# A change to a kernel

A Trainium2 kernel in raw Bass. Each change is traced through the code before it is run; then its result is given, and at the end why.

## The inputs

From the reference program:

~~~python
D_MODEL = 2048
BATCH = 1
SEQ = 256
DEPTH = 1
CHUNK = 64
EPS = 1e-6
S5_GROUPS = 32
S5_GROUP_DIM = 16
S5_WIDTH = S5_GROUPS * S5_GROUP_DIM
S5_STATE = 64
S5_DT_MIN = 1e-3
S5_DT_MAX = 1e-1
HG_HEADS = 6
HG_DK = 128
HG_DV = 128
HG_KEY_WIDTH = HG_HEADS * HG_DK
HG_WIDTH = HG_HEADS * HG_DV
ML_HEADS = 4
ML_DH = 192
ML_WIDTH = ML_HEADS * ML_DH
ML_CONV = 4
MIX_WIDTH = S5_WIDTH + HG_WIDTH + ML_WIDTH
N_BRANCH = 3
FFN_DIM = 5632
FFN_CONV = 3
IN_WIDTHS = (S5_WIDTH,
             HG_KEY_WIDTH, HG_KEY_WIDTH,
             HG_WIDTH, HG_WIDTH,
             ML_WIDTH, ML_WIDTH, ML_WIDTH,
             ML_HEADS, ML_HEADS,
             N_BRANCH * D_MODEL)
IN_TOTAL = 12040
_first_inputs = first_inputs
_narrow_inputs = first_inputs
Q_BLOCK = 128
D_PLE = 256
POOL_WIDTH = D_MODEL // 2
POOL_WINDOWS = (2, 4, 8, 16)
POOL_GROUPS = len(POOL_WINDOWS)
POOL_GROUP_WIDTH = POOL_WIDTH // POOL_GROUPS
V_HEAD = 128
MLA_HEADS = (D_MODEL // 2) // V_HEAD
QK_NOPE = 128
def setup_inputs(seed=0):
    out = dict(first_inputs(seed))
    for name, value in second_inputs(seed + 1).items():
        if name != "x":
            out[name + "_2"] = value
    return out
def setup_inputs(seed=0):
    import zlib
    import numpy as np
    out = dict(_drawn_inputs(seed))
    spreads = {}
    factors = {'mix_norm_gain_2': 8.0,
     'pool_scale_2': 7.062,
     'q_lat_gain_2': 8.0,
     'kv_lat_gain_2': 8.0,
     'w_uq_2': 4.839,
     'w_ukv_2': 3.541,
     'q_norm_gain_2': 8.0,
     'k_norm_gain_2': 8.0,
     'ffn_norm_gain_2': 8.0,
     'expert_u_2': 2.759,
     'ple_norm_gain_2': 64.0,
     'p_2': 3.546,
     'w_ple_gate_2': 5.296,
     'w_ple_proj_2': 3.546}
    for name, (base, spread) in spreads.items():
        noise = np.random.default_rng([zlib.crc32(name.encode()), seed]).standard_normal(out[name].shape)
        drawn = base * np.exp(spread * noise) if base else spread * noise
        out[name] = __import__('jax').numpy.asarray(drawn.astype(out[name].dtype))
    for name, factor in factors.items():
        out[name] = (out[name] * factor).astype(out[name].dtype)
    return out
~~~

## The kernel

This version passes the check below. Parts that the changes do not touch are left out, as marked.

~~~python
from contextlib import ExitStack
import numpy as np
import concourse.bass as bass
from concourse import mybir
F32 = mybir.dt.float32
F32R = mybir.dt.float32r
I32 = mybir.dt.int32
U32 = mybir.dt.uint32
ALU = mybir.AluOpType
ACT = mybir.ActivationFunctionType
AX = mybir.AxisListType
P = 128
T = 256
D = 2048
KD = D // P
EPS = 1e-6
SLOTS = 2
# ... lines 18 to 20 left out
HG = 6
MH, MD = 4, 192
FT = 44
# ... lines 24 to 26 left out
NK = 128
# ... lines 28 to 32 left out
ROUND = 1.5 * 2 ** 23
GATES_1 = 16
# ... lines 35 to 44 stand in the diff
                  ("v", 1), ("v2", 5), ("o", 6), ("if", 1), ("ga", GATES_1 - LATE), ("ga2", LATE), ("qk", 2), ("gb", 16), ("merge", 32),
                  ("wout", 16), ("up", 2 * FT), ("down", FT), ("in2", 17), ("uq", 2), ("uqr", 1),
                  ("pool", 1), ("ukn", 2), ("ukv", 2), ("wout2", 16), ("pq", 16), ("subk", 1),
                  ("eu", NK), ("ev", NK), ("pp", 2), ("pg", 16)):
    PANELS[_name] = _n
    _n += _k
NPANELS = _n
def _runs():
    names, runs = list(PANELS) + [None], []
    for a, b in zip(names, names[1:]):
        first, end, split = PANELS[a], NPANELS if b is None else PANELS[b], a in SPLIT
# ... lines 56 to 60 left out
ML_FIRST, ML_HEADS, ML_PER_HEAD, ML_ALL = 2, 7, 3, 19 + GATES_1
def ml_panel(j):
    return PANELS["cx"] + j if j < ML_FIRST else PANELS["cx2"] + j - ML_FIRST
SPLIT = ("v2", "o", "if", "ga", "ga2", "gb", "merge", "wout", "up", "down", "in2", "wout2", "pq", "eu", "ev", "pg")
# ... lines 65 to 87 left out
CC = {}
_n = 0
for _name, _k in (("ident", P), ("ones", P), ("iota", P), ("invfreq", 1), ("perm", 64), ("lane", 1), ("pick", 7)):
    CC[_name] = _n
    _n += _k
NCONST = _n
# ... lines 94 to 101 left out
OUT = {}
# ... lines 103 to 105 left out
    OUT[_name] = _n
# ... lines 107 to 114 left out
class Count:
    def __init__(self, eng, sem):
        self.eng, self.sem, self.base, self.i, self.per, self.k = eng, sem, 0, None, 0, 0
    def value(self):
        return self.base + self.k if self.i is None else self.i * self.per + (self.base + self.k)
    def mark(self, ins):
        ins.then_inc(self.sem, 1)
        self.k += 1
    def link(self, ins):
        self.mark(ins)
        self.eng.wait_ge(self.sem, self.value())
    def enter(self, i, per):
        self.base, self.k, self.i, self.per = self.base + self.k, 0, i, per
    def leave(self, times):
        assert self.k == self.per, (self.k, self.per)
        self.base, self.k, self.i = self.base + times * self.per, 0, None
def two_blocks_kernel(nc, xT, stream, params, consts, mixc, pT, pos, outT):
    ctx = ExitStack()
    with ctx:
# ... lines 134 to 139 left out
        con = sb("con", [P, NCONST])
# ... lines 141 to 143 left out
        with nc.sbuf_tensor("parked", [P, 8192], F32) as parked:
# ... lines 145 to 149 left out
        def within(name, at, n, dt):
            with nc.sbuf_tensor("below_" + name, [P, at], F32), nc.sbuf_tensor(name, [P, n], dt) as a:
                pass
            return a
# ... lines 154 to 157 left out
        alo = within("alo", AT2 + 8192, KD * T, F32R)
        with nc.sbuf_tensor("mhl", [P, 2 * KD * T], F32R) as mhl:
# ... lines 160 to 165 stand in the diff
        ps = ctx.enter_context(nc.psum_tensor("ps", [P, 8, BANK], F32))
        gates = nc.dram_tensor("gates", (NK * P * T, 1), F32, kind="Internal").ap()
# ... lines 168 to 176 left out
        def nx(n=KD):
            return area2(12288, n * T)
# ... lines 179 to 194 left out
        ZU, ZQ, ZF, ZI, ZG, ZC, ZV, ZO, ZIF, ZGA, ZGB = 0, 4, 10, 16, 22, 28, 34, 40, 46, 47, 63
# ... lines 196 to 201 left out
        hk = zt(ZF, HG)
        hcum = area(W1, HG * T)
        hds = [area(W1 + 1536, 8 * T), zt(ZGA + 6, 8)]
# ... lines 205 to 222 left out
            return ylo_all[:, k * T:(k + n) * T]
        hn1 = zt(ZGB, KD)
# ... lines 225 to 231 stand in the diff
        sq_final = area2(AT2, KD * T)
        sq_attn = area2(AT2, KD * T)
# ... lines 234 to 237 left out
        posi = area2(at2 + 14336 + 5 * T, T, 64).bitcast(I32)
# ... lines 239 to 249 left out
        A = area3(0, NK * T)
# ... lines 251 to 274 left out
        par_in, con_in, mix_in, pos_in, p_in, out_st = (sem(s) for s in ("par_in", "con_in", "mix_in", "pos_in", "p_in", "out_st"))
# ... lines 276 to 284 left out
        tile_hi, tile_lo = sem("tile_hi"), sem("tile_lo")
# ... lines 286 to 289 left out
        panel_done = sem("panel_done")
        evac_done = sem("evac_done")
# ... lines 292 to 294 left out
        S = {k: sem(k) for k in (
            "s5_dt", "s5_mi", "s5_ma", "s5_bcopied", "s5_angle", "s5_sin", "s5_bu", "s5_state", "s5_y",
            "s5_pre", "s5_gelu", "s5_glu", "s5_sig", "ya_done",
            "hg_lbx", "hg_lbe", "hg_sig", "hg_silu", "hg_f", "hg_ln", "hg_exp", "hg_decay", "hg_eq", "hg_ek",
            "hg_sc", "hg_masked", "hg_vt", "hg_vtc", "hg_o", "hg_oc", "hg_sq", "hg_ss", "hg_ms", "hg_rt",
            "yb_done", "ml_conv", "ml_ca", "ml_qk", "ml_qkc", "ml_ax", "ml_e", "ml_e1", "ml_ln", "ml_rows",
# ... lines 301 to 309 left out
        def turn(i, per, v):
            return v if i is None else i * per + v
        def wait_landed(eng, n, q, i=None, per=0):
            eng.wait_ge(landed[4 * (n % SLOTS) + q], turn(i, 16 * per // SLOTS, 16 * (n // SLOTS + 1)))
        def high_quarter(act, n, g, i=None, per=0):
            s, before = split_index(n), split_before(n)
            wait_landed(act, n, g, i, per)
            if before is not None and g < 3:
                act.wait_ge(quarter_used, turn(i, 3 * per, 3 * (s - 1) + g + 1))
            elif before is not None:
                act.wait_ge(panel_done, turn(i, per, before + 1))
            act.activation(quarters(whi, g), quarters(ring[:, n % SLOTS, :], g), ACT.Copy).then_inc(w_hi, 1)
        def high_parts(act, n, i=None, per=0):
            for g in range(4):
                high_quarter(act, n, g, i, per)
        def rests(eng, n, i=None, per=0):
            first, done = (0, w_lo_pool) if eng is nc.gpsimd else (1, w_lo_dve)
            for g in (first, first + 2):
                eng.wait_ge(w_hi, turn(i, 4 * per, 4 * split_index(n) + g + 1))
                eng.tensor_tensor(quarters(wlo, g), quarters(ring[:, n % SLOTS, :], g), quarters(whi, g).bitcast(F32),
                                  ALU.subtract).then_inc(done, 1)
        def rests_all(eng, n, i=None, per=0):
            for g in range(4):
                eng.wait_ge(w_hi, turn(i, 4 * per, 4 * split_index(n) + g + 1))
                eng.tensor_tensor(quarters(wlo, g), quarters(ring[:, n % SLOTS, :], g), quarters(whi, g).bitcast(F32),
                                  ALU.subtract).then_inc((w_lo_pool, w_lo_dve)[g % 2], 1)
        def rests_three(pool, n):
            for g in range(3):
                pool.wait_ge(w_hi, 4 * split_index(n) + g + 1)
                if g == 1:
                    pool.wait_ge(w_lo_dve, 2 * split_index(n))
                pool.tensor_tensor(quarters(wlo, g), quarters(ring[:, n % SLOTS, :], g), quarters(whi, g).bitcast(F32),
                                   ALU.subtract).then_inc((w_lo_pool, w_lo_dve)[g % 2], 1)
# ... lines 343 to 347 left out
        def rests_loop(eng, n, count):
            turns = count // 4 if count >= 8 else 0
            if turns:
                with eng.Fori(0, turns) as i:
                    for j in range(4):
                        rests(eng, n + j, i, 4)
            for j in range(4 * turns, count):
                rests(eng, n + j)
        def parts_of(name):
            return {"merged": (mhi, mlo), "y": (ahi, alo)}.get(name, (xhi, xlo))
        def x_high(act, name, q, src, i=None):
            c = slice(4 * q * T, 4 * (q + 1) * T) if i is None else bass.ds(i * (4 * T), 4 * T)
            act.activation(parts_of(name)[0][:, c], src[:, c], ACT.Copy).then_inc(x_hi, 1)
        def tile(m, i):
            return slice(m * T, (m + 1) * T) if i is None else bass.ds(i * (4 * T) + m * T, T)
# ... lines 363 to 375 left out
        def fold(eng, r, sq, q, ready=True):
            if ready:
                eng.wait_ge(rms_sq, 4 * r + q + 1)
            done = folded_dve if eng is nc.vector else folded_pool
            c, first = slice(4 * q * T, 4 * (q + 1) * T), sq[:, 0:4 * T]
            eng.tensor_tensor(first, first, sq[:, c], ALU.add).then_inc(done, 1)
            eng.wait_ge(done, FOLD[r] + q)
        def rest_one(eng, n, g):
            eng.wait_ge(w_hi, 4 * split_index(n) + g + 1)
            eng.tensor_tensor(quarters(wlo, g), quarters(ring[:, n % SLOTS, :], g), quarters(whi, g).bitcast(F32),
                              ALU.subtract).then_inc((w_lo_pool, w_lo_dve)[g % 2], 1)
        def x_rest(eng, name, src, q):
            c = slice(4 * q * T, 4 * (q + 1) * T)
            hi, lo = parts_of(name)
# ... lines 390 to 394 left out
        def _(sp):
# ... lines 396 to 415 left out
            for first, end, split in RUNS:
                first, end = first + SLOTS, min(end + SLOTS, NPANELS)
                turns = (end - first) // 2 if end - first >= 4 else 0
# ... lines 419 to 430 left out
        def _(pe):
# ... lines 432 to 455 left out
            def project_split(n, p, name, i=None, pern=4, perp=4, x=(xhi, xlo), tiles=None, middle=None):
                if i is not None or p >= 4:
                    pe.wait_ge(evac_done, turn(i, perp, p - 3))
                for g in range(4):
                    quarter_ready(n, g, i, pern)
                    if name:
                        pe.wait_ge((x_lo_pool, x_lo_dve)[g % 2], XQ[name] // 2 + g // 2 + 1)
                    for k in range(4 * g, 4 * g + 4):
                        t = slice(k * T, (k + 1) * T)
                        if tiles:
                            pe.wait_ge(t_lo, TILES[tiles] + k + 1)
                        mm = products(ps[:, p % 4, 0:T], k, x[0][:, t], x[1][:, t], k == 0, k == KD - 1)
                    mm.then_inc(quarter_used if g < 3 else panel_done, 1)
                    if middle and g == 1:
                        middle()
# ... lines 471 to 480 left out
            def split_loop(n, p, count, name=None, tiles=None, middle=None):
                done = 1 if name or tiles else 0
                if done:
                    project_split(n, p, name, tiles=tiles, middle=middle)
                turns = (count - done) // 4
                if turns:
                    with pe.Fori(0, turns) as i:
                        for j in range(done, done + 4):
                            project_split(n + j, p + j, None, i)
                for j in range(done + 4 * turns, count):
                    project_split(n + j, p + j, None)
            def project_loop(n, p, count, src, first=None):
                done = 4 if p == 0 else 0
                turns = (count - done) // 4
# ... lines 495 to 503 left out
            def square_quarter(r, sq, tiles, q, bank=4, i=None):
                pe.wait_ge(rms_sq, turn(i, 1, 4 * r + q + 1))
# ... lines 506 to 519 left out
            def split_residual(n, p, name, r, sq):
                x = parts_of(name)
                for j in range(4):
                    project_split(n + j, p + j, name if j == 0 else None, x=x)
# ... lines 524 to 537 stand in the diff
                        mm.then_inc(quarter_used if g < 3 else panel_done, 1)
                one(0, first=True)
                turns = (count - 2) // 4
                with pe.Fori(0, turns) as i:
                    for k in range(1, 5):
                        one(k, i)
                for k in range(1 + 4 * turns, count):
                    one(k, end=(k == count - 1))
# ... lines 546 to 559 left out
            pe.wait_ge(panel_done, PANELS["s5"])
            pe.sem_inc(panel_done, 1)
            def s5_inputs(g):
                pe.wait_ge(evac_done, g + 1)
                if g:
                    pe.wait_ge(S["s5_pre"], g)
                for j in range(4):
                    rows = slice(32 * j, 32 * j + 32)
# ... lines 568 to 725 left out
            def merge(m, i=None):
# ... lines 727 to 730 left out
                if m >= 2:
                    pe.wait_ge(S["branch_read"], m - 1 if i is None else i * 4 + (m - 1))
                for g in range(4):
# ... lines 734 to 738 left out
                    mm.then_inc(quarter_used if g < 3 else panel_done, 1)
# ... lines 740 to 743 left out
                    merge(m, i)
            split_residual(PANELS["wout"], OUT["wout"], "merged", 1, nx())
# ... lines 746 to 761 stand in the diff
            split_loop(PANELS["in2"] + 14, OUT["in2"] + 14, 3)
            o = 0
            def small(n, blocks, src, m=P, width=P, last=False):
# ... lines 765 to 775 left out
                if last:
                    pe.wait_ge(S["at_q"], o)
                    pe.sem_inc(panel_done, 1)
            def values(c):
# ... lines 780 to 791 left out
                pe.sem_inc(panel_done, 1)
# ... lines 793 to 883 left out
            def half_panel(j, g):
# ... lines 885 to 890 left out
                first = j // HALF * HALF
# ... lines 892 to 898 left out
                mm.then_inc(quarter_used if g < 3 else panel_done, 1)
# ... lines 900 to 917 left out
            for b in range(2):
                if b:
                    pe.wait_ge(S["pk_sc"], 4)
                for c in range(16):
                    if c % 4 == 0 and b == 0:
                        pe.wait_ge(evac_done, OUT["eu"])
# ... lines 924 to 927 left out
            mm.then_inc(panel_done, 1)
            split_loop(PANELS["eu"], OUT["eu"], NARROW, "eu")
# ... lines 930 to 937 stand in the diff
                n = PANELS["pp"] + half
                arrive(n)
# ... lines 940 to 947 left out
                mm.then_inc(panel_done, 1)
            pe.wait_ge(S["pp_ev"], 4)
            project_split(PANELS["pg"], OUT["pg"], None, tiles="ple")
# ... lines 951 to 954 left out
        def _(dve):
            step = Count(dve, dve_step)
            evac = Count(dve, evac_done)
            L = step.link
            N = {}
            def tell(name, ins):
                if name not in N:
                    N[name] = Count(dve, S[name])
                N[name].link(ins)
            def tt(out, a, b, op):
                return dve.tensor_tensor(out, a, b, op)
            def ts(out, a, s1, s2, op0, op1=None):
                return dve.tensor_scalar(out, a, s1, s2, op0) if op1 is None else dve.tensor_scalar(out, a, s1, s2, op0, op1)
# ... lines 968 to 986 left out
            def reduce_angle(ang, turns):
                L(ts(turns, ang, 1 / TWO_PI, ROUND, ALU.mult, ALU.add))
                L(ts(turns, turns, ROUND, None, ALU.subtract))
                for part in (PI_A, PI_B, PI_C):
                    L(stt(ang, turns, -part, ang, ALU.mult, ALU.add))
                return ts(ang, ang, 3.1415925, -3.1415925, ALU.min, ALU.max)
# ... lines 993 to 1122 left out
            def decayed_queries(h):
                dve.wait_ge(S["hg_decay"], h + 1)
                q = zt(ZQ + h).unsqueeze(1).to_broadcast([P, 4, T])
                for half, out in enumerate(heqs[h % 2]):
# ... lines 1127 to 1139 stand in the diff
                    L(tt(hmk.rearrange("p (l t) -> p l t", t=BANK), ps[:, 4 + 2 * b:6 + 2 * b, :],
                         mc("hgmask", 8 * P).rearrange("p (l t) -> p l t", t=BANK), ALU.mult))
                    tell("hg_masked", dve.tensor_reduce(hms[:, b * P:(b + 1) * P], hmk.rearrange("p (l t) -> p t l", t=P),
                                                        AX.X, ALU.add))
                dve.wait_ge(S["hg_sc"], 3 * h + 3)
                tell("hg_masked", dve.tensor_copy(hms[:, T:3 * P], ps[:, 4, 0:P]))
# ... lines 1146 to 1152 stand in the diff
                x, w = zt(ZC + k), mca[:, k * T:(k + 1) * T]
                dve.wait_ge(evac_done, ZC + k + 1)
# ... lines 1155 to 1169 left out
            dve.wait_ge(evac_done, ZIF + 1)
# ... lines 1171 to 1223 left out
            def merge(m, i=None):
                v = (lambda c, per: c if i is None else i * per + c)
                gate = (lambda k: zt(k + m) if i is None else z[:, bass.ds(i * (4 * T) + (k + m) * T, T)])
# ... lines 1227 to 1257 left out
            dve.wait_ge(evac_done, OUT["wout"])
# ... lines 1259 to 1265 left out
            def ffn_pair(u, i=None):
                for half, f in ((0, fa), (1, fb)):
# ... lines 1268 to 1272 left out
                    dve.wait_ge(panel_done, turn(i, 4, PANELS["up"] + 2 * u + half + 1))
# ... lines 1274 to 1276 left out
                    L(stt(f[:, 1:T], fx[:, 0:T - 1], w(1), f[:, 1:T], ALU.mult, ALU.add))
                    evac.link(stt(f[:, 2:T], fx[:, 0:T - 2], w(0), f[:, 2:T], ALU.mult, ALU.add))
# ... lines 1279 to 1286 stand in the diff
                for u in range(2, 4):
# ... lines 1288 to 1294 stand in the diff
                for b in range(8):
                    c = slice(b * BANK, (b + 1) * BANK)
                    dve.wait_ge(S["row_turned"], 8 * r + b + 1)
                    tell("res_done", tt(res[:, c], src[:, c], ps[:, b, :], ALU.add))
# ... lines 1299 to 1313 stand in the diff
                    for k in range(1, 5):
                        tile_rest(k, src, before, i)
                        rests(dve, n + k, i, 4)
                    tile_c.leave(turns)
                for k in range(1 + 4 * turns, count):
# ... lines 1319 to 1352 stand in the diff
            project2(14)
            normalise(5, z2t(12, 4), z2t(12, 4), "kv_lat", 4, 5, lambda: project2(15))
            project2(16)
# ... lines 1356 to 1379 left out
            for c in range(8):
                if c < 7:
                    dve.wait_ge(S["po_y"], c + 1)
                else:
                    dve.wait_ge(panel_done, PANELS["pool"] + 1)
# ... lines 1385 to 1479 left out
            eu = PANELS["eu"] + 1
# ... lines 1481 to 1529 left out
            for n in range(eu, PANELS["eu"] + OWN + 1):
                rest_last(dve, n)
            dve.wait_ge(w_lo_pool, 2 * split_index(PANELS["eu"] + OWN + 1))
# ... lines 1533 to 1556 stand in the diff
                for k in range(1, 9):
                    gate(k + 1, i)
                    tile_rest(k, A, FT, i, 8)
# ... lines 1560 to 1577 left out
            def gate(j, i=None):
                if 1 < j < KD - 1:
                    rests(dve, PANELS["pg"] + j + 1, i, 4)
                dve.wait_ge(panel_done, turn(i, 4, PANELS["pg"] + j + 1))
                if j >= 2:
                    dve.wait_ge(S["gate_act"], turn(i, 4, j - 1))
                evac.link(tt(gx[j % 2], ps[:, j % 4, 0:T], rstd[:], ALU.mult))
            def finish(j, i=None):
                dve.wait_ge(S["gate_act"], turn(i, 4, j + 1))
# ... lines 1587 to 1606 left out
        def _(act):
            step = Count(act, act_step)
            evac = Count(act, evac_done)
            sq_c, rt_c = Count(act, rms_sq), Count(act, rms_rt)
            N = {}
            def tell(name, ins):
                if name not in N:
                    N[name] = Count(act, S[name])
                N[name].link(ins)
            def fn(out, x, f, **kw):
                return act.activation(out, x, f, **kw)
            def squares(src, dst, tiles, ready=None):
                for q in range(4):
                    if ready:
                        ready(q)
                    c = slice(q * tiles // 4 * T, (q + 1) * tiles // 4 * T)
                    sq_c.link(fn(dst[:, c], src[:, c], ACT.Square))
# ... lines 1624 to 1626 left out
            def high_and_squares(n, p, name, sq):
                with act.Fori(0, 4) as i:
                    sq_c.enter(i, 1)
                    for j in range(4):
                        high_parts(act, n + j, i, 4)
                        act.wait_ge(evac_done, i * 4 + (p + j + 1))
# ... lines 1633 to 1636 left out
            def high_loop(n, count):
                if count >= 4:
                    with act.Fori(0, count // 4) as i:
                        for j in range(4):
                            high_parts(act, n + j, i, 4)
                for j in range(count // 4 * 4, count):
                    high_parts(act, n + j)
            def accumulation_high(n, count, src, before, gated=None):
                def tile(k, i=None):
                    act.wait_ge(panel_done, turn(i, 4, n + k - 1))
                    if gated is not None:
# ... lines 1648 to 1654 stand in the diff
                        tile(k, i)
                        high_parts(act, n + k, i, 4)
                for k in range(1 + 4 * turns, count):
                    tile(k)
                    high_parts(act, n + k)
            def rows_out(n, rows):
                act.wait_ge(panel_done, n)
                for b in range(4, 8):
                    tell("row_act", fn(rows[:, b * BANK:(b + 1) * BANK], ps[:, b, :], ACT.Copy))
            def read_outputs(n, p, count, dst, at):
                turns = 0 if count < 8 else (count - 1) // 4 if is_split(n) else count // 4
                if turns:
                    with act.Fori(0, turns) as i:
                        evac.enter(i, 4)
                        for j in range(4):
                            if is_split(n):
                                high_parts(act, n + j + 1, i, 4)
                            act.wait_ge(panel_done, i * 4 + (n + j + 1))
                            evac.link(fn(dst[:, bass.ds(i * (4 * T) + (at + j) * T, T)], ps[:, (p + j) % 4, 0:T], ACT.Copy))
                        evac.leave(turns)
                for j in range(4 * turns, count):
                    if is_split(n) and j < count - 1:
                        high_parts(act, n + j + 1)
                    act.wait_ge(panel_done, n + j + 1)
                    evac.link(fn(dst[:, (at + j) * T:(at + j + 1) * T], ps[:, (p + j) % 4, 0:T], ACT.Copy))
            def read_ahead(n, p, count):
                for j in range(count):
                    if split_after(n + j) <= n + j + 2:
                        high_parts(act, split_after(n + j))
                    act.wait_ge(panel_done, n + j + 1)
# ... lines 1685 to 1688 left out
            squares(res, hn1, KD, lambda q: act.wait_ge(x_in[q], 16))
# ... lines 1690 to 1706 left out
            for m in range(4):
                if m < 3:
                    act.wait_ge(S["s5_glu"], m + 1)
                else:
                    act.wait_ge(panel_done, PANELS["glu"] + 1)
# ... lines 1712 to 1720 left out
            def decay(h):
                act.wait_ge(S["hg_exp"], h + 1)
                tell("hg_decay", fn(hds[h % 2], hds[h % 2], ACT.Exp))
# ... lines 1724 to 1726 left out
            def values(h):
                act.wait_ge(S["hg_vt"], h + 1)
                if h >= 2:
                    act.wait_ge(S["hg_o"], h - 1)
                tell("hg_vtc", fn(hvts[h % 2], ps[:, 6, 0:T], ACT.Copy))
# ... lines 1732 to 1742 stand in the diff
            tell("hg_sq", fn(zt(ZF, HG), yt(4, HG), ACT.Square))
            read_ahead(ml_panel(j), ZC + j, 3)
# ... lines 1745 to 1795 left out
            for k, n in Y_PARTS:
                fn(yhi(k, n), yt(k, n), ACT.Copy).then_inc(y_hi, 1)
            def gate(m, i=None):
                high_parts(act, PANELS["merge"] + 2 * m + 1, i, 8)
                act.wait_ge(panel_done, turn(i, 8, PANELS["merge"] + 2 * m + 1))
                if m >= 2:
                    act.wait_ge(S["branch_read"], m - 1 if i is None else i * 4 + (m - 1))
                evac.link(fn(mg[3 + m % 2], ps[:, (OUT["gc"] + m) % 4, 0:T], ACT.Sigmoid))
                high_parts(act, PANELS["merge"] + 2 * m + 2, i, 8)
# ... lines 1805 to 1818 left out
            def ffn_pair(u, i=None):
# ... lines 1820 to 1822 left out
                    root(1)
                act.wait_ge(evac_done, turn(i, 4, OUT["up"] + 2 * u + 1))
# ... lines 1825 to 1830 stand in the diff
                    ffn_pair(u, i)
                N["ff_silu"].leave(FT // 2 - 1)
            act.wait_ge(S["ff_out"], FT)
# ... lines 1834 to 1836 left out
            for m in range(KD):
                if m % 2 == 0:
                    act.wait_ge(S["res_done"], m // 2 + 1)
# ... lines 1840 to 1853 stand in the diff
            act.wait_ge(evac_done, OUT["in2"] + 8)
            squares(z2t(12, 4), sq[:, 4 * T:8 * T], 4)
            high_loop(PANELS["in2"] + 11, 2)
# ... lines 1857 to 1860 left out
            act.wait_ge(S["rp_angle"], 1)
            step.link(fn(cos, ang, ACT.Sin, scale=0.5))
            tell("rp_sin", fn(sin, ang, ACT.Sin))
            act.wait_ge(evac_done, OUT["in2"] + 9)
            tell("at_sq", fn(vkr, z2t(16)[0:64, :], ACT.Square))
            def take(o):
# ... lines 1867 to 1872 left out
                rows = 64 if 8 <= o < 16 else P
# ... lines 1874 to 1908 left out
            for j in range(HALF, KD):
                high_parts(act, PANELS["wout2"] + j + 1)
                act.wait_ge(evac_done, OUT["wout2"] + j + 1)
# ... lines 1912 to 1925 left out
            for g in range(8):
                if g < 7:
                    act.wait_ge(S["pk_s"], g + 1)
                else:
                    act.wait_ge(panel_done, PANELS["subk"] + 1)
                tell("pk_sc", fn(s12[:, g * BANK:(g + 1) * BANK], ps[:, 4 + g % 4, :], ACT.Copy))
            def experts(e, count):
                with act.Fori(0, count // 4) as i:
                    evac.enter(i, 4)
                    for j in range(4):
                        high_parts(act, PANELS["eu"] + e + j + 1, i, 4)
                        act.wait_ge(panel_done, i * 4 + (PANELS["eu"] + e + j + 1))
                        evac.link(fn(A[:, bass.ds(i * (4 * T) + (e + j) * T, T)], ps[:, j, 0:T], ACT.Gelu_apprx_tanh))
                    evac.leave(count // 4)
            experts(0, 24)
            act.wait_ge(S["pk_g"], 1)
# ... lines 1942 to 1955 stand in the diff
            def projected(b):
                if b % 4 < 3:
                    act.wait_ge(S["pp_out"], b // 4 * 3 + b % 4 + 1)
                else:
                    act.wait_ge(panel_done, PANELS["pp"] + b // 4 + 1)
# ... lines 1961 to 1973 left out
            def embed(m, i=None):
                if 1 < m < KD - 1:
                    high_parts(act, PANELS["pg"] + m + 1, i, 4)
                act.wait_ge(evac_done, turn(i, 4, OUT["pg"] + m + 1))
                if m >= 4:
                    act.wait_ge(S["out_ready"], turn(i, 4, m - 3))
# ... lines 1980 to 1990 left out
        def _(pool):
            def rests_alone(n, count):
                turns = count // 4 if count >= 8 else 0
                if turns:
                    with pool.Fori(0, turns) as i:
                        for j in range(4):
                            rests_all(pool, n + j, i, 4)
                for j in range(4 * turns, count):
# ... lines 1999 to 2016 stand in the diff
            rests_all(pool, PANELS["gb"])
            for k in range(1, GATES_SHARED + 1):
# ... lines 2019 to 2023 left out
            pool.dma_start(res[:], xT).then_inc(x_back, 16)
# ... lines 2025 to 2036 left out
            pool.dma_start(posi, pos).then_inc(pos_in, 16)
            pool.memset(zeros, 0.0).then_inc(S["zero_set"], 1)
            pool.wait_ge(S["zero_set"], 1)
            with pool.Fori(0, 16) as i:
                for j in range(4):
                    rests(pool, PANELS["up"] + 1 + j, i, 4)
# ... lines 2043 to 2051 stand in the diff
            for j in range(HALF + 1):
                rests_all(pool, PANELS["wout2"] + j)
# ... lines 2054 to 2059 left out
            pool.wait_ge(evac_done, OUT["wout2"] + KD)
            pool.dma_start(outT, res[:]).then_inc(res_parked, 16)
# ... lines 2062 to 2080 left out
            pool.wait_ge(panel_done, PANELS["ev"])
            pool.wait_ge(res_parked, 16)
            pool.dma_start(res2, outT).then_inc(res_back, 16)
            pool.wait_ge(w_lo_pool, 2 * split_index(PANELS["ev"] + 1))
            with pool.Fori(0, NK // 8 - 1) as i:
                for q in range(2):
                    for j in range(4):
                        rests(pool, PANELS["ev"] + 1 + 4 * q + j, i, 8)
                    pool.wait_ge(S["gated"], turn(i, 8, 4 * q + 4))
                    gate_load(q + 2, i)
            pool.wait_ge(panel_done, PANELS["ev"] + NK - 8)
# ... lines 2092 to 2108 left out
def _layout(i):
# ... lines 2110 to 2185 left out
    for name, src in (("mix", "mix_norm"), ("ffn", "ffn_norm"), ("final", "final_norm"), ("mix2", "mix_norm_gain_2"),
                      ("ffn2", "ffn_norm_gain_2"), ("ple", "ple_norm_gain_2"), ("s5_d", "s5_d"), ("b_glu", "s5_b_glu"),
                      ("hg_lb", "hg_lower_bounds"), ("hg_norm", "hg_norm"), ("conv_b", "ml_conv_b"), ("ml_norm", "ml_norm"),
                      ("pool_scale", "pool_scale_2"), ("q_lat", "q_lat_gain_2"), ("kv_lat", "kv_lat_gain_2")):
# ... lines 2190 to 2199 left out
    for name, src in (("qn", "q_norm_gain_2"), ("kn", "k_norm_gain_2")):
        col(name + "_n", a[src][:P].reshape(P, 1))
        col(name + "_r", a[src][P:].reshape(64, 1))
    con = np.zeros((P, NCONST), f32)
# ... lines 2204 to 2206 left out
    con[:64, CC["invfreq"]] = np.tile(f32(10000.0) ** (-np.arange(0, 64, 2, dtype=f32) / f32(64)), 2)
# ... lines 2208 to 2244 left out
~~~

## The check

Each version is built for the chip and then run in the instruction-level simulator with its race detector on. The run must end, and the outputs must be finite and agree with the reference within bounds. A version can fail by a data race, a semaphore race, a deadlock, NaN or inf, wrong values, a read of memory that it has not written, or a refusal by the build. The simulator fills memory that was never written with NaN and refuses most reads of bytes that still belong to an earlier tile. The race detector takes semaphore waits and drains, with what follows from them, as order. Queue order serves between TensorE's matmuls and transposes, except in the row-tile case below; on another engine it does not order a compute instruction's write after an earlier compute instruction's read, whatever the distance. It also counts as data races, when nothing orders them, two engines on one PSUM bank and 32-partition quadrant, reads included; two matmuls from different row tiles of one tiling mode into one bank and quadrant; and two Pool instructions in which different Q7 cores both read or both write the same 16 partitions, the cores being counted from each operand's start partition. A wait on an engine's compute instruction covers its earlier compute instructions. Most reads of SBUF or PSUM bytes last written under another tensor's name are refused, padding included.

## Change 1, to the kernel above

~~~diff
--- before.py
+++ after.py
@@ -35,10 +35,10 @@
 LATE = 10
 GATES_SHARED = 11
 GATES_HEAD = 2
-OWN = 32
+OWN = 29
 HALF = 8
 IN2 = (*range(8, 17), *range(8))
-NARROW = OWN + 4
+NARROW = OWN + 3
 PANELS = {}
 _n = 0
 for _name, _k in (("u", 4), ("s5", 1), ("q", 6), ("f", 6), ("i", 6), ("og", 6), ("cx", 2), ("glu", 1), ("cx2", 4),
@@ -160,6 +160,8 @@
             mhi, mlo = (mhl[:, k * KD * T:(k + 1) * KD * T] for k in range(2))
         yhi_most, yhi_last = within("yhi_most", 32 * T, 15 * T, F32R), within("yhi_last", W1 + 6 * T, T, F32R)
         ylo_all = within("ylo_all", Y0, KD * T, F32R)
+        first_down, first_ev = ([first[:, k * T:(k + 1) * T] for k in range(2)]
+                                for first in (within("first_down", 12288, 2 * T, F32R), within("first_ev", NK * T, 2 * T, F32R)))
         arena2 = sb("arena2", [P, ARENA2])
         res = sb("res", [P, KD * T])
         thi, tlo = ([xhi[:, k * T:(k + 1) * T] for k in (a, a + 1)] for a in (0, 14))
@@ -225,7 +227,7 @@
         mg = [area(W1 + k * T, T) for k in range(6)]
         gff = area2(0, FT * T)
         fa, fb = (area2((FT + k) * T, T) for k in range(2))
-        fsilu = ps[:, 5, 0:T]
+        fsilu = ps[:, 7, 0:T]
         rows1 = area2(0, 2 * D)
         at2 = AT2
         ahi = mhi
@@ -524,14 +526,18 @@
                 with pe.Fori(0, 3) as i:
                     for j in range(4, 8):
                         project_split(n + j, p + j, None, i, x=x)
-            def accumulate_all(n, count, tiles_before):
+            def accumulate_all(n, count, tiles_before, p_end, first_tile, last_read):
                 def one(k, i=None, first=False, end=False):
                     pe.wait_ge(tile_lo, turn(i, 4, tiles_before + k + 1))
                     for g in range(4):
                         quarter_ready(n + k, g, i, 4)
+                        if first:
+                            pe.wait_ge(evac_done, next(p for p in range(p_end - 4, p_end) if p % 4 == g) + 1)
+                            if g == 3:
+                                last_read()
                         w = slice(g * BANK, (g + 1) * BANK)
                         for b in range(2):
-                            hi, lo = (a[k % 2][:, b * P:(b + 1) * P] for a in (thi, tlo))
+                            hi, lo = (a[:, b * P:(b + 1) * P] for a in (first_tile if first else (thi[k % 2], tlo[k % 2])))
                             pe.matmul(ps[:, 4 * b + g, :], hi, whi[:, w], start=first, stop=False)
                             pe.matmul(ps[:, 4 * b + g, :], hi, wlo[:, w], start=False, stop=False)
                             mm = pe.matmul(ps[:, 4 * b + g, :], lo, whi[:, w], start=False, stop=end)
@@ -746,16 +752,15 @@
             project_split(PANELS["up"], OUT["up"], None, tiles="ffn")
             project_split(PANELS["up"] + 1, OUT["up"] + 1, None, middle=lambda: folded_sums(1, nx()))
             split_loop(PANELS["up"] + 2, OUT["up"] + 2, 2 * FT - 2)
-            pe.wait_ge(S["ff_out"], FT)
-            pe.wait_ge(evac_done, OUT["in2"])
-            accumulate_all(PANELS["down"], FT, 0)
+            accumulate_all(PANELS["down"], FT, 0, OUT["in2"], first_down, lambda: pe.wait_ge(S["ff_out"], FT))
             turn_sums(0, rows1)
             pe.wait_ge(S["res_done"], OUT["in2"] % 4 + 1)
             project_split(PANELS["in2"], OUT["in2"], None, tiles="mix2")
             project_split(PANELS["in2"] + 1, OUT["in2"] + 1, None)
+            project_split(PANELS["in2"] + 2, OUT["in2"] + 2, None)
             folded_sums(2, sq_final)
             folded_sums(3, nx(), 5)
-            split_loop(PANELS["in2"] + 2, OUT["in2"] + 2, 9)
+            split_loop(PANELS["in2"] + 3, OUT["in2"] + 3, 8)
             sum_squares(4, sq, 4)
             split_loop(PANELS["in2"] + 11, OUT["in2"] + 11, 3)
             sum_squares(5, sq[:, 4 * T:8 * T], 4, 5)
@@ -930,8 +935,7 @@
             with pe.Fori(0, (NK - NARROW) // 4) as i:
                 for j in range(NARROW, NARROW + 4):
                     project_wide(PANELS["eu"] + j, OUT["eu"] + j, i)
-            pe.wait_ge(evac_done, OUT["pg"])
-            accumulate_all(PANELS["ev"], NK, FT)
+            accumulate_all(PANELS["ev"], NK, FT, OUT["pg"], first_ev, lambda: None)
             turn_sums(1, rows2)
             pe.wait_ge(p_in, 16)
             for half in range(2):
@@ -1127,13 +1131,13 @@
                     d = hds[h % 2][:, half * 4 * T:(half + 1) * 4 * T]
                     ins = tt(out.rearrange("p (l t) -> p l t", t=T), d.rearrange("p (l t) -> p l t", t=T), q, ALU.mult)
                     tell("hg_eq", ins) if half else L(ins)
+                d = hds[h % 2].rearrange("p (l t) -> p l t", t=T)
+                tell("hg_ek", tt(d, d, hk[:, h * T:(h + 1) * T].unsqueeze(1).to_broadcast([P, 8, T]), ALU.mult))
             decays(0)
             decayed_queries(0)
             decays(1)
             for h in range(HG):
                 n = ml_panel(ML_HEADS + ML_PER_HEAD * h)
-                if h + 1 < HG:
-                    decayed_queries(h + 1)
                 rest_last(dve, n)
                 for b in range(2):
                     dve.wait_ge(S["hg_sc"], 3 * h + b + 1)
@@ -1146,7 +1150,11 @@
                 rest_last(dve, n + 1)
                 if h + 2 < HG:
                     decays(h + 2)
+                if h == 0:
+                    decayed_queries(1)
                 rest_last(dve, n + 2)
+                if h + 2 < HG:
+                    decayed_queries(h + 2)
                 dve.wait_ge(S["hg_o"], h + 1)
                 tell("hg_oc", dve.tensor_copy(yt(4 + h), ps[:, 5, 0:T]))
             for k in range(6):
@@ -1279,8 +1287,15 @@
                 dve.wait_ge(S["ff_silu"], turn(i, 2, u + 1))
                 out = gff[:, u * T:(u + 1) * T] if i is None else gff[:, bass.ds(i * (2 * T) + u * T, T)]
                 tell("ff_out", tt(out, fsilu, fb, ALU.mult))
+            tile_c = Count(dve, tile_lo)
+            def tile_rest(k, src, before, i=None, per=4, buffers=None):
+                dve.wait_ge(tile_hi, turn(i, per, before + k + 1))
+                c = src[:, k * T:(k + 1) * T] if i is None else src[:, bass.ds(i * (per * T) + k * T, T)]
+                hi, lo = buffers or (thi[k % 2], tlo[k % 2])
+                tile_c.mark(tt(lo, c, hi.bitcast(F32), ALU.subtract))
             for u in range(2):
                 ffn_pair(u)
+            tile_rest(0, gff, 0, buffers=first_down)
             with dve.Fori(0, FT // 2 - 1) as i:
                 for c, per in ((step, 12), (evac, 4), (N["ff_out"], 2)):
                     c.enter(i, per)
@@ -1288,7 +1303,7 @@
                     ffn_pair(u, i)
                 for c in (step, evac, N["ff_out"]):
                     c.leave(FT // 2 - 1)
-            def add_all(n, src, r, rows, name):
+            def add_all(n, src, r, rows, name, between=None):
                 dve.wait_ge(panel_done, n)
                 for b in range(4):
                     tell("row_dve", dve.tensor_copy(rows[:, b * BANK:(b + 1) * BANK], ps[:, b, :]))
@@ -1299,15 +1314,11 @@
                     if b:
                         for m in (2 * b - 2, 2 * b - 1):
                             tile_low(dve, name, m)
+                    if between:
+                        between(b)
                 for m in (KD - 2, KD - 1):
                     tile_low(dve, name, m)
-            tile_c = Count(dve, tile_lo)
-            def tile_rest(k, src, before, i=None, per=4):
-                dve.wait_ge(tile_hi, turn(i, per, before + k + 1))
-                c = src[:, k * T:(k + 1) * T] if i is None else src[:, bass.ds(i * (per * T) + k * T, T)]
-                tile_c.mark(tt(tlo[k % 2], c, thi[k % 2].bitcast(F32), ALU.subtract))
             def accumulation_rests(n, count, src, before):
-                tile_rest(0, src, before)
                 turns = (count - 1) // 4
                 with dve.Fori(0, turns) as i:
                     tile_c.enter(i, 4)
@@ -1319,34 +1330,43 @@
                     tile_rest(k, src, before)
                     rests(dve, n + k)
             accumulation_rests(PANELS["down"], FT, gff, 0)
-            add_all(PANELS["down"] + FT, res, 0, rows1, "mix2")
-            rests(dve, PANELS["in2"])
-            rests(dve, PANELS["in2"] + 1)
-            for q in range(1, 4):
-                fold(dve, 3, nx(), q)
+            def first_rests(b):
+                if b in (2, 4):
+                    rest_one(dve, PANELS["in2"], b - 1)
+            add_all(PANELS["down"] + FT, res, 0, rows1, "mix2", first_rests)
+            n = PANELS["in2"]
+            rests(dve, n + 1)
+            fold(dve, 3, nx(), 1)
+            rest_one(dve, n + 2, 1)
+            fold(dve, 3, nx(), 2)
+            fold(dve, 3, nx(), 3)
+            rest_one(dve, n + 2, 3)
+            rest_one(dve, n + 3, 1)
             dve.wait_ge(rms_ss, 4)
             r1, r12 = rr[:, 0:T], rr[:, T:2 * T]
             rms_c["ms"].link(ts(r1, ps[:, 5, 0:T], 1.0 / D, EPS, ALU.mult, ALU.add))
             L(ts(rstd[:], r1, EPS, None, ALU.mult))
             rms_c["ms"].link(stt(r12, ps[:, 4, 0:T], 1.0 / D, rstd[:], ALU.mult, ALU.add))
-            rests(dve, PANELS["in2"] + 2)
+            rest_one(dve, PANELS["in2"] + 3, 3)
             dve.wait_ge(rms_rt, 4)
             L(dve.reciprocal(rr, rr))
             evac.base, evac.k = OUT["in2"], 0
             ang, krg, cos, sin, kro = rope
-            dve.wait_ge(pos_in, 16)
-            L(dve.tensor_copy(ang, posi))
-            L(ts(ang, ang, con[0:64, CC["invfreq"]:CC["invfreq"] + 1], None, ALU.mult))
-            tell("rp_angle", reduce_angle(ang, krg))
             def project2(j):
-                if 2 <= j < 16:
+                if 3 <= j < 16:
                     rests(dve, PANELS["in2"] + j + 1)
                 dve.wait_ge(panel_done, PANELS["in2"] + j + 1)
                 evac.link(tt(z2t(IN2[j]), ps[:, (OUT["in2"] + j) % 4, 0:T], r12, ALU.mult))
                 if j < KD:
                     c = slice(j * T, (j + 1) * T)
                     step.mark(stt(res[:, c], res[:, c], pc("final", j), r1, ALU.mult, ALU.mult))
-            for j in range(12):
+            for j in range(6):
+                project2(j)
+            dve.wait_ge(pos_in, 16)
+            L(dve.tensor_copy(ang, posi))
+            L(ts(ang, ang, con[0:64, CC["invfreq"]:CC["invfreq"] + 1], None, ALU.mult))
+            tell("rp_angle", reduce_angle(ang, krg))
+            for j in range(6, 12):
                 project2(j)
             normalise(4, z2t(8, 4), z2t(8, 4), "q_lat", 4, 4, lambda: project2(12))
             project2(13)
@@ -1533,24 +1553,30 @@
             for j in range(OWN + 1, NARROW + 1):
                 rests_all(dve, PANELS["eu"] + j)
             evac.base, evac.k = OUT["eu"] + NARROW, 0
-            with dve.Fori(0, (NK - NARROW) // 4) as i:
+            def expert(j, i=None):
+                rests_all(dve, PANELS["eu"] + j + 1, i, 4)
+                dve.wait_ge(panel_done, turn(i, 4, PANELS["eu"] + j + 1))
+                c = A[:, j * T:(j + 1) * T] if i is None else A[:, bass.ds(i * (4 * T) + j * T, T)]
+                evac.link(dve.tensor_reduce(c, ps[:, j % 4, :].rearrange("p (a t) -> p t a", a=2), AX.X, ALU.add))
+            turns = (NK - NARROW) // 4 - 1
+            with dve.Fori(0, turns) as i:
                 evac.enter(i, 4)
                 for j in range(NARROW, NARROW + 4):
-                    rests_all(dve, PANELS["eu"] + j + 1, i, 4)
-                    dve.wait_ge(panel_done, turn(i, 4, PANELS["eu"] + j + 1))
-                    evac.link(dve.tensor_reduce(A[:, bass.ds(i * (4 * T) + j * T, T)],
-                                                ps[:, j % 4, :].rearrange("p (a t) -> p t a", a=2), AX.X, ALU.add))
-                evac.leave((NK - NARROW) // 4)
-            dve.wait_ge(S["ex_act"], NK - NARROW)
+                    expert(j, i)
+                evac.leave(turns)
             N["gated"] = Count(dve, S["gated"])
             def gate(k, i=None):
                 if k % 4 == 0:
                     dve.wait_ge(gates_in[k // 4 % 2], turn(i, 16, 16 * (k // 8 + 1)))
                 c = A[:, k * T:(k + 1) * T] if i is None else A[:, bass.ds(i * (8 * T) + k * T, T)]
                 tell("gated", tt(c, c, gate_ring[k // 4 % 2][:, k % 4 * T:(k % 4 + 1) * T], ALU.mult))
-            for k in range(2):
-                gate(k)
-            tile_rest(0, A, FT)
+            for j in range(NK - 4, NK):
+                expert(j)
+                if j == NK - 3:
+                    for k in range(2):
+                        gate(k)
+                    tile_rest(0, A, FT, buffers=first_ev)
+            dve.wait_ge(S["ex_act"], NK - NARROW)
             with dve.Fori(0, NK // 8 - 1) as i:
                 tile_c.enter(i, 8)
                 N["gated"].enter(i, 8)
@@ -1648,7 +1674,6 @@
                         act.wait_ge(gated, turn(i, 4, k + 1))
                     c = src[:, k * T:(k + 1) * T] if i is None else src[:, bass.ds(i * (4 * T) + k * T, T)]
                     fn(thi[k % 2], c, ACT.Copy).then_inc(tile_hi, 1)
-                tile(0)
                 turns = (count - 1) // 4
                 with act.Fori(0, turns) as i:
                     for k in range(1, 5):
@@ -1732,11 +1757,13 @@
             values(0)
             for h in range(HG):
                 j = ML_HEADS + ML_PER_HEAD * h
-                if h + 1 < HG:
-                    decay(h + 1)
+                if h == 0:
+                    decay(1)
                 read_ahead(ml_panel(j), ZC + j, 2)
                 if h + 1 < HG:
                     values(h + 1)
+                if h + 2 < HG:
+                    decay(h + 2)
                 read_ahead(ml_panel(j + 2), ZC + j + 2, 1)
             j = ML_HEADS + ML_PER_HEAD * HG
             act.wait_ge(S["hg_oc"], HG)
@@ -1825,6 +1852,8 @@
                 tell("ff_silu", fn(fsilu, fa, ACT.Silu))
             for u in range(2):
                 ffn_pair(u)
+            act.wait_ge(S["ff_out"], 1)
+            fn(first_down[0], gff[:, 0:T], ACT.Copy).then_inc(tile_hi, 1)
             with act.Fori(0, FT // 2 - 1) as i:
                 N["ff_silu"].enter(i, 2)
                 for u in range(2, 4):
@@ -1840,14 +1869,19 @@
                 tile_high(act, "mix2", m)
                 c = slice(m * T, (m + 1) * T)
                 (sq_c if m % 4 == 3 else step).link(fn(sq_final[:, c], res[:, c], ACT.Square, scale=pc("final", m)))
-            squares(res, nx(), KD)
-            high_parts(act, PANELS["in2"] + 1)
-            high_parts(act, PANELS["in2"] + 2)
+                if 11 <= m < 14:
+                    high_quarter(act, PANELS["in2"] + 1, m - 11)
+            high_quarter(act, PANELS["in2"] + 1, 3)
+            for q in range(4):
+                c = slice(4 * q * T, 4 * (q + 1) * T)
+                sq_c.link(fn(nx()[:, c], res[:, c], ACT.Square))
+                high_quarter(act, PANELS["in2"] + 2, q)
+            high_parts(act, PANELS["in2"] + 3)
             act.wait_ge(rms_ms, 4)
             fn(rr, rr, ACT.Sqrt).then_inc(rms_rt, 2)
             rt_c.k += 2
             ang, _, cos, sin, _ = rope
-            high_loop(PANELS["in2"] + 3, 7)
+            high_loop(PANELS["in2"] + 4, 6)
             act.wait_ge(evac_done, OUT["in2"] + 4)
             squares(z2t(8, 4), sq[:, 0:4 * T], 4)
             high_parts(act, PANELS["in2"] + 10)
@@ -1942,14 +1976,22 @@
             tell("pk_e", fn(cval, cval, ACT.Exp))
             experts(24, NARROW - 24)
             N["ex_act"] = Count(act, S["ex_act"])
-            with act.Fori(0, (NK - NARROW) // 4) as i:
+            def expert(j, i=None):
+                high_parts(act, PANELS["eu"] + j + 1, i, 4)
+                act.wait_ge(evac_done, turn(i, 4, OUT["eu"] + j + 1))
+                c = A[:, j * T:(j + 1) * T] if i is None else A[:, bass.ds(i * (4 * T) + j * T, T)]
+                tell("ex_act", fn(c, c, ACT.Gelu_apprx_tanh))
+            turns = (NK - NARROW) // 4 - 1
+            with act.Fori(0, turns) as i:
                 N["ex_act"].enter(i, 4)
                 for j in range(NARROW, NARROW + 4):
-                    high_parts(act, PANELS["eu"] + j + 1, i, 4)
-                    act.wait_ge(evac_done, turn(i, 4, OUT["eu"] + j + 1))
-                    c = A[:, bass.ds(i * (4 * T) + j * T, T)]
-                    tell("ex_act", fn(c, c, ACT.Gelu_apprx_tanh))
-                N["ex_act"].leave((NK - NARROW) // 4)
+                    expert(j, i)
+                N["ex_act"].leave(turns)
+            for j in range(NK - 4, NK):
+                expert(j)
+                if j == NK - 2:
+                    act.wait_ge(S["gated"], 1)
+                    fn(first_ev[0], A[:, 0:T], ACT.Copy).then_inc(tile_hi, 1)
             evac.base, evac.k = OUT["pg"], 0
             accumulation_high(PANELS["ev"], NK, A, FT, S["gated"])
             rows_out(PANELS["ev"] + NK, rows2)
@@ -1999,18 +2041,9 @@
                     rests_all(pool, n + j)
             for q in range(4):
                 x_rest(pool, "hn", hn1, q)
-            ek = Count(pool, S["hg_ek"])
-            def decayed_keys(h):
-                pool.wait_ge(S["hg_eq"], h + 1)
-                d = hds[h % 2].rearrange("p (l t) -> p l t", t=T)
-                ek.link(pool.tensor_tensor(d, d, hk[:, h * T:(h + 1) * T].unsqueeze(1).to_broadcast([P, 8, T]), ALU.mult))
-            decayed_keys(0)
             for h in range(HG):
                 n = ml_panel(ML_HEADS + ML_PER_HEAD * h)
-                rests_three(pool, n)
-                if h + 1 < HG:
-                    decayed_keys(h + 1)
-                for k in range(1, ML_PER_HEAD):
+                for k in range(ML_PER_HEAD):
                     rests_three(pool, n + k)
             pool.wait_ge(w_lo_dve, 2 * split_index(PANELS["ga2"]))
             rests_alone(PANELS["ga2"], LATE)
@@ -2043,9 +2076,11 @@
                 pool.dma_start(gate_rows[:, bass.ds(i * D, D)], zeros).then_inc(zeroed, 16)
             rests_loop(pool, PANELS["up"] + 65, 3 * FT - 64)
             pool.wait_ge(zeroed, 256)
-            for q in range(1, 4):
+            for q in (1, 2):
                 fold(pool, 2, sq_final, q)
-            rests_loop(pool, PANELS["in2"] + 1, 16)
+            rests(pool, PANELS["in2"] + 1)
+            fold(pool, 2, sq_final, 3)
+            rests_loop(pool, PANELS["in2"] + 2, 15)
             pool.wait_ge(S["at_ms"], 2)
             x_rest(pool, "y", y2, 0)
             pool.wait_ge(w_lo_dve, 2 * split_index(PANELS["wout2"]))
~~~

### Trace

1. The diff, hunk by hunk.
 - `OWN` 32→29, `NARROW` 36→32: moves the split of the eu panels between the narrow and wide paths.
 - New SBUF names `first_down` (offset 12288, 2·T) and `first_ev` (offset NK·T, 2·T).
 - `fsilu`: PSUM bank 5→7.
 - PE `accumulate_all`: per-bank waits on `evac_done`, a `last_read` hook, and `first_tile` operands. The two callers drop their whole-bank waits.
 - PE in2: panel 2 is projected before the folded sums.
 - DVE takes over decayed keys (`hg_ek`) from Pool. `decayed_queries` and ACT `decay` move.
 - DVE `tile_rest` gains `buffers`. Tile 0 of down is produced after the first two `ffn_pair` calls.
 - `add_all` gains `between`. The in2 rests are split with `rest_one`, and the rope angle moves later.
 - DVE eu: `expert` is a function. The last four turns are peeled, with gates and tile 0 of ev inside.
 - ACT: `tile(0)` leaves `accumulation_high`, and first tiles are made after `ffn_pair` and inside the peeled experts. In2 highs are interleaved.
 - Pool: decayed keys are removed and the folds reordered.

2. Constants. NK − NARROW = 96, so 24 turns of four. With one group peeled, 23 loop turns cover j = 32..123 and the tail covers 124..127. ACT `experts(24, 8)` gives two turns. PE keeps 24 turns. `split_loop` with 32 takes 1 + 7·4 + 3. DVE `range(OWN + 1, NARROW + 1)` is 30..32. The counts agree in the printed lines; Pool's eu lines are left out.

3. `first_down` overlaps `nx()` if `within` and `area2` share a base, as the offsets suggest. Is `nx()` still being read? `folded_sums(1, nx())` is the `middle` of panel up+1, and DVE waits `panel_done` up+2 for the second half of pair 0. The first `ff_out` follows that, and ACT waits `ff_out` ≥ 1 before writing `first_down[0]`. The read is therefore over. ACT writes the high half and DVE the low half under the same names, before PE's wait on `tile_lo` ≥ 1. The printed users close this; the place of `zeros` is left out.

4. Does the new order for down tile 0 hang? DVE runs pairs 0 and 1, then waits `tile_hi` ≥ 1. ACT runs pairs 0 and 1, whose `evac_done` needs DVE meets inside those same pairs, then waits `ff_out` ≥ 1 from DVE's pair 0. Every increment needed precedes DVE's block. This one closes. Afterwards `accumulation_high` makes k = 1..40 in ten turns and 41..43 singly, so `tile_hi` ends at 1 + 43 = 44 = FT.

5. PSUM in `accumulate_all`. Group g writes banks g and 4+g. Banks 0..3 each wait for the evacuation of the last panel in that bank, since `range(p_end - 4, p_end)` contains each residue once. Bank 7 holds `fsilu`, and g = 3 waits for `ff_out` ≥ FT. For down, banks 4–6 held earlier sums whose readers come before the ffn pairs. No conflict shows in the printed code.

6. HG heads. DVE writes `d = d * hk` after its two query products, and `tell` makes it wait for its own instruction. `decays(h + 2)` overwrites `hds[h % 2]` only after `S["hg_sc"]` ≥ 3h+3, so PE's score reads are finished. `decayed_queries(h + 2)` waits `hg_decay`, which comes from ACT `decay(h + 2)`, which waits `hg_exp` from DVE `decays(h + 2)` earlier on the queue. ACT first runs `values(h + 1)`, whose `hg_o` need is h, already produced by the previous head. PE's own order there is left out; the printed waits show no cycle.

7. In2. ACT's highs of in2+2 follow the use of in2+1, whose odd rests DVE does before its folds. DVE's `rest_one(n + 3, 1)` needs ACT's high of in2+3, quarter 1, which needs PE to use in2+2 quarter 1. DVE has already done quarters 1 and 3 of in2+2. `rest_one(n + 3, 3)` needs `panel_done` of in2+2, which PE issues before the folded sums. Pool finishes `rests` of in2+1 and then its last fold. This closes.

8. The peeled eu tail. DVE runs:
 `for j in range(NK - 4, NK): expert(j)` and, `if j == NK - 3`, `gate(0)`, `gate(1)`, then `tile_rest(0, A, FT, buffers=first_ev)`.
 `tile_rest` opens with `dve.wait_ge(tile_hi, turn(i, per, before + k + 1))`, that is `tile_hi` ≥ FT + 1 = 45.
 Are the inputs of the gates ready? DVE's `evac.link` waits for its own total on `evac_done`, which includes ACT's earlier narrow increments, so A[0] and A[1] are written. The gates proceed once `gates_in[0]` has arrived.

9. Who raises `tile_hi` from 44 to 45? Only ACT: `fn(first_ev[0], A[:, 0:T], ACT.Copy).then_inc(tile_hi, 1)`, under `if j == NK - 2`, placed after `expert(j)`. The later `tile` calls in `accumulation_high` come after this in ACT's program.
 For j = NK − 2 = 126, ACT's `expert(126)` does `act.wait_ge(evac_done, turn(i, 4, OUT["eu"] + j + 1))`, that is `evac_done` ≥ OUT["eu"] + 127.

10. What value can `evac_done` have then? DVE set `evac.base = OUT["eu"] + NARROW` (+32). The loop adds 92, reaching +124, after j = 123. The tail's j = 124 gives +125, and j = 125 = NK − 3 gives +126. The next increment, +127, comes from DVE's `expert(126)`, which stands after `tile_rest(0, ...)` on the same queue.
 So DVE waits for `tile_hi` = 45 with `evac_done` at +126, and ACT waits for `evac_done` = +127 before it can raise `tile_hi`. Each waits for the other.

11. Could something else release it? Wide evacuations are DVE's alone, and ACT's narrow ones ended at +32. PE only reads `evac_done`. ACT's `evac.base, evac.k = OUT["pg"], 0` comes after its tail. The wait in `turn` with i = None is the plain value, so no off-by-one helps. The gate needs `S["gated"]` ≥ 1, which DVE provides, but ACT never reaches that wait. The cycle holds on every schedule, because each engine issues its waits in program order.

12. Weighing. Down's first tile has the same shape as ev's, but there ACT's work before the copy needs only evacuations DVE has already done. In the eu tail the ACT copy sits one expert too late relative to DVE's wait. No race or bad read was found before that point in the printed lines; the least visible item is what occupied the `first_ev` bytes, on left-out lines. The certain fault is the DVE–ACT cycle on `tile_hi` and `evac_done` near the end of the expert panels. The forecast is a run that stops there, deadlocked.

Verdict before the run: it deadlocks (chance of passing: 3 in 100).

### Result

The version deadlocked.

~~~text
DeadlockException: Deadlock detected!
simulate(): machine quiescent with 44 timeline(s) still parked — deadlock:
  core 0 I-14033: parked on SemWait { wait: SyncWait { sync_type: semaphore, id: 130, ant_name: Some("tile_hi"), wait_mode: sem_ge_imm, wait_value: Some(45), wait_reg: None }, receive_overhead_ns: 7 }
  core 0 I-17971: parked on SemWait { wait: SyncWait { sync_type: semaphore, id: 141, ant_name: Some("evac_done"), wait_mode: sem_ge_imm, wait_value: Some(375), wait_reg: None }, receive_overhead_ns: 8 }
  core 0 I-20376: parked on SemWait { wait: SyncWait { sync_type: semaphore, id: 140, ant_name: Some("panel_done"), wait_mode: sem_ge_imm, wait_value: Some(449), wait_reg: None }, receive_overhead_ns: 8 }
  core 0 I-20609: parked on SemWait { wait: SyncWait { sync_type: semaphore, id: 121, ant_name: Some("w_lo_pool"), wait_mode: sem_ge_reg, wait_value: None, wait_reg: Some("SP_tmp_461") }, receive_overhead_ns: 0 }
[cut]
~~~

## Trying a fix

Steps 9 and 10 found this fault: the message's `tile_hi` 45 is DVE's FT + 1 at NK - 3, and `evac_done` 375 is ACT's wait in `expert(126)`. DVE's first `ev` tile must follow its own `expert(126)`, matching ACT's NK - 2; ACT's order then stays.

~~~diff
--- before.py
+++ after.py
@@ -1573,5 +1573,5 @@
             for j in range(NK - 4, NK):
                 expert(j)
-                if j == NK - 3:
+                if j == NK - 2:
                     for k in range(2):
                         gate(k)
~~~

DVE now raises `evac_done` in `expert(126)` before it waits for `tile_hi`. ACT can finish its expert, see `gated` from the gates and raise `tile_hi` to 45; both then enter the last expert. No count changes. The remaining risk is a fault hidden after this point, chiefly an unordered earlier or later use of the `first_ev` bytes, whose neighbours are on left-out lines, or the new per-bank waits. Chance of passing: 83 in 100.

The patched version passed the check.

The pass confirms that the cycle is gone and that no fault shows behind it; the patched version was not run on a chip. The patch cures the fault, but gives up starting DVE's gates and first tile ahead of `expert(126)`. The cause's "must follow its own `expert(126)`" holds only while ACT's copy stays at `NK - 2`: by the code, the copy could move to `NK - 3`, where `expert(125)` needs only count 126.

## Why change 1 failed

The rule comes from the code: a wait can be met only by an increment that does not itself stand behind it. In the kernel before the change, both first-tile operations came after all the experts. DVE waited `S["ex_act"]` ≥ NK - NARROW before its gates, and ACT's `tile(0)` opened `accumulation_high`. A chip would hang too (not run): the hang page of the Trainium skill names unsatisfiable semaphore waits as a cause.

The trace in hindsight. The forecast was right. Steps 8 to 10 decided it, and they hold. Step 1's "last four turns" is a slip: one turn, of four experts, is peeled, as step 2 counts. Steps 3, 5 and 6 rested partly on left-out lines: the place of `zeros`, the earlier PSUM readers and PE's order among the heads. The doubt about the `first_ev` bytes in step 12 was also on left-out lines. The patched version passed with all of those places unchanged, so the checker found no fault there.

To carry over. When two engines hand work to each other, in peeled loops or elsewhere, write out for each wait the semaphore value its partner can have reached by that point, and check that the producing line does not need an increment queued behind the consumer's wait.
